# Moving the routing of two token tiles within the attention schedule, releasing an expert weight load earlier, and combining the two expert results per token on TensorE in the tail

A Trainium2 kernel in raw Bass, reviewed for correctness before it was run.

## The reference

~~~python
import math, functools
import jax, jax.numpy as jnp
from jax import lax
import numpy as np
D_MODEL = 1024
BATCH = 1
SEQ = 128
DEPTH = 1
DEC_BATCH = 1
DEC_SEQ = 512
PAST_LEN = 128
GRID_W = 64
H_ATT = 8
HEAD_DIM = 64
D_ATT = H_ATT * HEAD_DIM
D_HYENA = 512
D_MIX = D_ATT + D_HYENA
D_IN = 3 * D_ATT + 3 * D_HYENA
NA_ROWS = 8
NA_COLS = 16
Q_BLOCK = 128
SHORT_CONV = 3
FILTER_BANDS = 16
EMB_DIM = 1 + 2 * FILTER_BANDS
FILTER_FF = 64
DECAY_TARGET = 1e-2
FAST_DECAY_PCT = 0.3
SLOW_DECAY_PCT = 1.5
MIN_DECAY = math.log(DECAY_TARGET) / SLOW_DECAY_PCT
MAX_DECAY = math.log(DECAY_TARGET) / FAST_DECAY_PCT
N_GROUPS = 4
EXPERTS_PER_GROUP = 4
N_EXPERTS = N_GROUPS * EXPERTS_PER_GROUP
TOP_K = 2
D_EXPERT = 512
N_MOD = 6
EPS = 1e-6
NEG_INF = -1e30
kernel_name = "hybrid_na_hyena_hmoe_diffusion_step"
f32 = jnp.float32
def rms_norm(x, g):
    xf = x.astype(f32)
    y = xf * lax.rsqrt(jnp.mean(xf * xf, axis=-1, keepdims=True) + EPS)
    return (y * g.astype(f32)).astype(x.dtype)
def ada_mod(cond, w, b):
    m = jax.nn.silu(cond) @ w + b
    m = m.reshape(cond.shape[0], N_MOD, 1, D_MODEL)
    return tuple(m[:, i] for i in range(N_MOD))
def split_projection(proj):
    B, L, _ = proj.shape
    q, k, v, hy = jnp.split(proj, [D_ATT, 2 * D_ATT, 3 * D_ATT], axis=-1)
    shp = (B, L, H_ATT, HEAD_DIM)
    return q.reshape(shp), k.reshape(shp), v.reshape(shp), hy
def context_attention(q, k, v):
    B, S, H, Dh = q.shape
    nb = S // Q_BLOCK
    qb = (q * (Dh ** -0.5)).reshape(B, nb, Q_BLOCK, H, Dh).transpose(1, 0, 2, 3, 4)
    def block(qi):
        s = jnp.einsum('bqhd,bkhd->bhqk', qi, k).astype(f32)
        p = jax.nn.softmax(s, axis=-1).astype(v.dtype)
        return jnp.einsum('bhqk,bkhd->bqhd', p, v)
    o = lax.map(block, qb)
    return o.transpose(1, 0, 2, 3, 4).reshape(B, S, H * Dh)
def neighbourhood_attention(q, k, v, k_ctx, v_ctx, rpb):
    B, L, H, Dh = q.shape
    rows = L // GRID_W
    kh = min(NA_ROWS, rows)
    r = np.arange(rows)
    rs = np.clip(r - kh // 2, 0, rows - kh)
    row_idx = rs[:, None] + np.arange(kh)[None, :]
    col = np.arange(GRID_W)
    cs = np.clip(col - NA_COLS // 2, 0, GRID_W - NA_COLS)
    col_mask = (col[None, :] >= cs[:, None]) & (col[None, :] < cs[:, None] + NA_COLS)
    dr = row_idx - r[:, None] + NA_ROWS - 1
    dc = np.clip(col[None, :] - col[:, None] + NA_COLS - 1, 0, 2 * NA_COLS - 2)
    qg = (q * (Dh ** -0.5)).reshape(B, rows, GRID_W, H, Dh)
    kg = k.reshape(B, rows, GRID_W, H, Dh)[:, row_idx]
    vg = v.reshape(B, rows, GRID_W, H, Dh)[:, row_idx]
    s_lat = jnp.einsum('brqhd,brkwhd->bhrqkw', qg, kg).astype(f32)
    bias = rpb[:, dr[:, None, :, None], dc[None, :, None, :]].astype(f32)
    s_lat = jnp.where(col_mask[:, None, :], s_lat + bias[None], NEG_INF)
    s_ctx = jnp.einsum('brqhd,bchd->bhrqc', qg, k_ctx).astype(f32)
    nk = kh * GRID_W
    s = jnp.concatenate([s_lat.reshape(B, H, rows, GRID_W, nk), s_ctx], axis=-1)
    p = jax.nn.softmax(s, axis=-1).astype(v.dtype)
    p_lat = p[..., :nk].reshape(B, H, rows, GRID_W, kh, GRID_W)
    p_ctx = p[..., nk:]
    o = (jnp.einsum('bhrqkw,brkwhd->brqhd', p_lat, vg)
         + jnp.einsum('bhrqc,bchd->brqhd', p_ctx, v_ctx))
    return o.reshape(B, L, H * Dh)
def short_conv(u, w, b):
    L = u.shape[1]
    pad = SHORT_CONV // 2
    up = jnp.pad(u, ((0, 0), (pad, pad), (0, 0)))
    y = b
    for j in range(SHORT_CONV):
        y = y + up[:, j:j + L] * w[j]
    return y
def hyena_filters(L, w1, b1, w2, b2, w3, freq):
    t = jnp.linspace(0.0, 1.0, L, dtype=f32)[:, None]
    w = 2.0 * math.pi * jnp.arange(L, dtype=f32)[:, None] / L
    fb = jnp.linspace(1e-4, FILTER_BANDS - 1, FILTER_BANDS, dtype=f32)[None, :]
    z = jnp.concatenate([t, jnp.cos(fb * w), -jnp.sin(fb * w)], axis=-1)
    fr = freq.astype(f32)
    h = jnp.sin(fr * (z @ w1.astype(f32) + b1.astype(f32)))
    h = jnp.sin(fr * (h @ w2.astype(f32) + b2.astype(f32)))
    h = h @ w3.astype(f32)
    deltas = jnp.abs(jnp.linspace(MIN_DECAY, MAX_DECAY, D_HYENA, dtype=f32))
    decay = jnp.exp(-t * deltas[None, :])
    return h[:, :D_HYENA] * decay, h[:, D_HYENA:] * decay
def bidirectional_long_conv(u, h_fwd, h_bwd):
    L = u.shape[1]
    n = 2 * L
    two_sided = jnp.concatenate([h_fwd, jnp.zeros((1, D_HYENA), f32), h_bwd[1:][::-1]], axis=0)
    U = jnp.fft.rfft(u, n=n, axis=1)
    K = jnp.fft.rfft(two_sided, n=n, axis=0)
    return jnp.fft.irfft(U * K[None], n=n, axis=1)[:, :L]
def hyena_mixer(hy, lp):
    L = hy.shape[1]
    uc = short_conv(hy, lp['conv_w'], lp['conv_b'])
    x0, x1, v = jnp.split(uc, 3, axis=-1)
    z = (v * x1).astype(f32)
    h_fwd, h_bwd = hyena_filters(L, lp['filt_w1'], lp['filt_b1'], lp['filt_w2'],
                                 lp['filt_b2'], lp['filt_w3'], lp['filt_freq'])
    y = bidirectional_long_conv(z, h_fwd, h_bwd) + z * lp['hyena_skip'].astype(f32)
    return (y * x0.astype(f32)).astype(hy.dtype)
def hier_moe(h, lp):
    B, L, D = h.shape
    xt = h.reshape(B * L, D)
    g_prob = jax.nn.softmax((xt @ lp['router_grp_w']).astype(f32) + lp['router_grp_b'].astype(f32), axis=-1)
    g_idx = jnp.argmax(g_prob, axis=-1)
    g_w = jnp.take_along_axis(g_prob, g_idx[:, None], axis=-1)
    e_logit = ((xt @ lp['router_exp_w']).astype(f32) + lp['router_exp_b'].astype(f32))
    e_logit = e_logit.reshape(-1, N_GROUPS, EXPERTS_PER_GROUP)
    e_logit = jnp.take_along_axis(e_logit, g_idx[:, None, None], axis=1)[:, 0]
    e_prob = jax.nn.softmax(e_logit, axis=-1)
    top_w, top_i = lax.top_k(e_prob, TOP_K)
    top_w = top_w / jnp.sum(top_w, axis=-1, keepdims=True)
    expert_id = g_idx[:, None] * EXPERTS_PER_GROUP + top_i
    combine = jnp.sum(jax.nn.one_hot(expert_id, N_EXPERTS, dtype=f32) * (g_w * top_w)[..., None], axis=1)
    hid = jax.nn.silu(jnp.einsum('td,edf->tef', xt, lp['w_gate'])) * jnp.einsum('td,edf->tef', xt, lp['w_up'])
    hid = hid * combine[..., None].astype(hid.dtype)
    out = jnp.einsum('tef,efd->td', hid, lp['w_down'])
    return out.reshape(B, L, D)
def trunk_layer(x, cond, lp, attend):
    sh1, sc1, gt1, sh2, sc2, gt2 = ada_mod(cond, lp['w_ada'], lp['b_ada'])
    h = rms_norm(x, lp['norm1_g']) * (1.0 + sc1) + sh1
    q, k, v, hy = split_projection(h @ lp['w_in'])
    att = attend(q, k, v)
    hyo = hyena_mixer(hy, lp)
    merged = jnp.concatenate([rms_norm(att, lp['gnorm_att']), rms_norm(hyo, lp['gnorm_hyena'])], axis=-1)
    x = x + gt1 * (merged @ lp['w_out'])
    h2 = rms_norm(x, lp['norm2_g']) * (1.0 + sc2) + sh2
    x = x + gt2 * hier_moe(h2, lp)
    return x, k, v
def setup_inputs(seed: int = 0) -> dict:
    key = jax.random.key(seed)
    ks = jax.random.split(key, 40)
    nrm = lambda k, shape, s: jax.random.normal(k, shape, f32) * s
    return {
        'x_prompt': nrm(ks[0], (BATCH, SEQ, D_MODEL), 1.0),
        'x_sample': nrm(ks[1], (DEC_BATCH, DEC_SEQ, D_MODEL), 1.0),
        'cache_k': nrm(ks[2], (DEC_BATCH, DEPTH, PAST_LEN, H_ATT, HEAD_DIM), 1.0),
        'cache_v': nrm(ks[3], (DEC_BATCH, DEPTH, PAST_LEN, H_ATT, HEAD_DIM), 1.0),
        'c': nrm(ks[4], (DEC_BATCH, D_MODEL), 1.0),
        'c_ctx': nrm(ks[5], (D_MODEL,), 1.0),
        'w_ada': nrm(ks[6], (DEPTH, D_MODEL, N_MOD * D_MODEL), 0.5 * D_MODEL ** -0.5),
        'b_ada': nrm(ks[7], (DEPTH, N_MOD * D_MODEL), 0.05),
        'norm1_g': 1.0 + nrm(ks[8], (DEPTH, D_MODEL), 0.02),
        'w_in': nrm(ks[9], (DEPTH, D_MODEL, D_IN), D_MODEL ** -0.5),
        'rpb': nrm(ks[10], (DEPTH, H_ATT, 2 * NA_ROWS - 1, 2 * NA_COLS - 1), 0.5),
        'conv_w': nrm(ks[11], (DEPTH, SHORT_CONV, 3 * D_HYENA), SHORT_CONV ** -0.5),
        'conv_b': nrm(ks[12], (DEPTH, 3 * D_HYENA), 0.02),
        'filt_w1': nrm(ks[13], (DEPTH, EMB_DIM, FILTER_FF), EMB_DIM ** -0.5),
        'filt_b1': nrm(ks[14], (DEPTH, FILTER_FF), 0.02),
        'filt_w2': nrm(ks[15], (DEPTH, FILTER_FF, FILTER_FF), FILTER_FF ** -0.5),
        'filt_b2': nrm(ks[16], (DEPTH, FILTER_FF), 0.02),
        'filt_w3': nrm(ks[17], (DEPTH, FILTER_FF, 2 * D_HYENA), FILTER_FF ** -0.5),
        'filt_freq': 1.0 + nrm(ks[18], (DEPTH, FILTER_FF), 0.1),
        'hyena_skip': nrm(ks[19], (DEPTH, D_HYENA), 1.0),
        'gnorm_att': 1.0 + nrm(ks[20], (DEPTH, D_ATT), 0.02),
        'gnorm_hyena': 1.0 + nrm(ks[21], (DEPTH, D_HYENA), 0.02),
        'w_out': nrm(ks[22], (DEPTH, D_MIX, D_MODEL), D_MIX ** -0.5),
        'norm2_g': 1.0 + nrm(ks[23], (DEPTH, D_MODEL), 0.02),
        'router_grp_w': nrm(ks[24], (DEPTH, D_MODEL, N_GROUPS), D_MODEL ** -0.5),
        'router_grp_b': nrm(ks[25], (DEPTH, N_GROUPS), 0.01),
        'router_exp_w': nrm(ks[26], (DEPTH, D_MODEL, N_EXPERTS), D_MODEL ** -0.5),
        'router_exp_b': nrm(ks[27], (DEPTH, N_EXPERTS), 0.01),
        'w_gate': nrm(ks[28], (DEPTH, N_EXPERTS, D_MODEL, D_EXPERT), D_MODEL ** -0.5),
        'w_up': nrm(ks[29], (DEPTH, N_EXPERTS, D_MODEL, D_EXPERT), D_MODEL ** -0.5),
        'w_down': nrm(ks[30], (DEPTH, N_EXPERTS, D_EXPERT, D_MODEL), D_EXPERT ** -0.5),
        'final_g': 1.0 + nrm(ks[31], (D_MODEL,), 0.02),
    }
def reference(x_prompt, x_sample, cache_k, cache_v, c, c_ctx,
              w_ada, b_ada, norm1_g, w_in, rpb, conv_w, conv_b,
              filt_w1, filt_b1, filt_w2, filt_b2, filt_w3, filt_freq, hyena_skip,
              gnorm_att, gnorm_hyena, w_out, norm2_g,
              router_grp_w, router_grp_b, router_exp_w, router_exp_b,
              w_gate, w_up, w_down, final_g):
    xp = x_prompt
    xs = x_sample
    k_states = []
    v_states = []
    for l in range(DEPTH):
        lp = {
            'w_ada': w_ada[l], 'b_ada': b_ada[l], 'norm1_g': norm1_g[l], 'w_in': w_in[l],
            'conv_w': conv_w[l], 'conv_b': conv_b[l],
            'filt_w1': filt_w1[l], 'filt_b1': filt_b1[l], 'filt_w2': filt_w2[l],
            'filt_b2': filt_b2[l], 'filt_w3': filt_w3[l], 'filt_freq': filt_freq[l],
            'hyena_skip': hyena_skip[l], 'gnorm_att': gnorm_att[l], 'gnorm_hyena': gnorm_hyena[l],
            'w_out': w_out[l], 'norm2_g': norm2_g[l],
            'router_grp_w': router_grp_w[l], 'router_grp_b': router_grp_b[l],
            'router_exp_w': router_exp_w[l], 'router_exp_b': router_exp_b[l],
            'w_gate': w_gate[l], 'w_up': w_up[l], 'w_down': w_down[l],
        }
        xp, k_ctx_new, v_ctx_new = trunk_layer(xp, c_ctx[None, :], lp, context_attention)
        k_states.append(k_ctx_new)
        v_states.append(v_ctx_new)
        attend_lat = functools.partial(neighbourhood_attention, k_ctx=cache_k[:, l],
                                       v_ctx=cache_v[:, l], rpb=rpb[l])
        xs, _, _ = trunk_layer(xs, c, lp, attend_lat)
    y_prompt = rms_norm(xp, final_g)
    y_sample = rms_norm(xs, final_g)
    new_k = jnp.stack(k_states, axis=1)
    new_v = jnp.stack(v_states, axis=1)
    return (y_prompt, y_sample, new_k, new_v)
_drawn_inputs = setup_inputs
def setup_inputs(seed=0):
    import zlib
    import numpy as np
    out = dict(_drawn_inputs(seed))
    spreads = {}
    factors = {'norm1_g': 3.099,
     'conv_b': 5.926,
     'filt_b1': 5.33,
     'filt_b2': 3.489,
     'gnorm_att': 8.0,
     'gnorm_hyena': 8.0,
     'norm2_g': 4.809,
     'router_grp_b': 8.0,
     'router_exp_b': 8.0,
     'final_g': 22.686,
     'cache_k': 8.0,
     'cache_v': 8.0,
     'rpb': 8.0}
    for name, (base, spread) in spreads.items():
        noise = np.random.default_rng([zlib.crc32(name.encode()), seed]).standard_normal(out[name].shape)
        drawn = base * np.exp(spread * noise) if base else spread * noise
        out[name] = __import__('jax').numpy.asarray(drawn.astype(out[name].dtype))
    for name, factor in factors.items():
        out[name] = (out[name] * factor).astype(out[name].dtype)
    return out
~~~

## The kernel before

This version passed the check below.

Parts that the change does not touch are left out, as marked.

~~~python
import math
from contextlib import ExitStack
import numpy as np
import concourse.bass as bass
from concourse import mybir
F32 = mybir.dt.float32
F16 = mybir.dt.float16
F32R = mybir.dt.float32r
I32 = mybir.dt.int32
U32 = mybir.dt.uint32
ALU = mybir.AluOpType
ACT = mybir.ActivationFunctionType
AX = mybir.AxisListType.X
P = 128
D = 1024
KT = D // P
LAT, CTX = 512, 128
TOK = LAT + CTX
NT = TOK // P
CT = NT - 1
H, DH = 8, 64
CH = 512
CB = CH // P
GRID_W, NA_ROWS, NA_COLS = 64, 8, 16
ROWS = LAT // GRID_W
FF, EMB = 64, 33
NG, EPG = 4, 4
NE = NG * EPG
FE = 512
EPS = 1e-6
TWO_PI = 2.0 * math.pi
ROUND = 1.5 * 2.0 ** 23
PI_A = float(np.float32(6.28125))
PI_B = float(np.float32(np.float32(1.9353071795e-3) * 1.0))
PI_B = float(np.floor(PI_B * 2 ** 22) / 2 ** 22)
PI_C = float(np.float32(TWO_PI - PI_A - PI_B))
CAP = 128
BASE = 2048
QW = 1024
HALVES = 2
WQ, WK, WV, WX0, WX1, WVH = range(6)
HY = [WVH, WX1, WX0]
ADA_GROUPS, ADA_PARTS = 3, 4
AW = 2048
QUAD = 32
def key_tiles(b):
    return [t for t in (b - 1, b, b + 1) if 0 <= t < CT] if b < CT else []
PAIRS = H // 2
def heads(v):
    return 2 * v, 2 * v + 1
STEPS = PAIRS * NT + 9
FILL = {2: [("wh", 0, 0)], 3: [("wh", 1, 0)], 4: [("wh", 2, 0)], 5: [("wh", 3, 0)], 6: [("wh", 0, 1)],
        7: [("wa", 0, 0)], 8: [("wa", 0, 1)], 9: [("wh", 1, 1)], 10: [("wh", 2, 1)], 11: [("wa", 1, 0)],
        12: [("wa", 1, 1), ("h2", 0)], 13: [("wh", 3, 1)], 14: [("wh", 4, 0)], 15: [("wa", 2, 0)],
        16: [("wa", 2, 1), ("h2", 1)], 17: [("wh", 4, 1)], 19: [("wa", 3, 0)], 20: [("wa", 3, 1), ("h2", 2)],
        21: [("wa", 4, 0)], 22: [("wa", 4, 1), ("h2", 3)], 28: [("h2", 4)]}
SUMS = [f for v in range(STEPS) for f in FILL.get(v, ()) if f[0] != "h2"]
LATE_STEP = PAIRS * NT + 1
ADDED = {f: i + 1 for i, f in enumerate(SUMS)}
def fillers_out(v):
    if v == LATE_STEP:
        return []
    return (FILL[v - 1] if v == LATE_STEP + 1 else []) + FILL.get(v, [])
def stat_of(v):
    return v // PAIRS - 1 if v > PAIRS and v % PAIRS == 2 and v // PAIRS <= NT else None
def psum_jobs():
    jobs = []
    turn = [0, 0]
    def add(name, eng, bank=None):
        if bank is None:
            bank = turn[0] % 6
            turn[0] += 1
        jobs.append((name, bank, eng))
    for layer in range(2):
        for i in range(2):
            add((f"mlp{layer + 1}", i), "dve")
        if layer == 0:
            add(("ckT",), "act")
    for t in range(NT):
        for d in range(2):
            add(("filt", t, d), "dve")
    for kt in range(2):
        for par in (1, 0):
            for ri in range(2):
                add(("kf", kt, ri, par), "act" if par else "dve")
            if (kt, par) == (0, 0):
# ... lines 87 to 123 left out
    for t in range(NT):
        add(("V", t), "act")
    add(("ada", 2), "dve", 7)
    add(("nk",), "act")
    for v in range(-1, STEPS):
        if v + 1 < PAIRS * NT:
            for u in heads(v + 1):
                add(("s", u), "dve", u % 2)
        if stat_of(v) is not None:
            add(("ast", stat_of(v)), "dve", 7)
        for f in FILL.get(v, ()):
            if f[0] == "h2":
                for g in range(2):
                    add(("h2T", f[1], g), "act", 5 + turn[1] % 2)
                    turn[1] += 1
                add(("rt", f[1]), "dve", 7)
            else:
                add(f, "dve", 5 + turn[1] % 2)
                turn[1] += 1
        if 1 <= v <= PAIRS * NT and v % PAIRS == 0:
            add(("o", v // PAIRS - 1), "dve", 4)
        if 0 <= v < PAIRS * NT:
            for u in heads(v):
                add(("pt", u), "act", 2 + u % 2)
    add(("rank",), "dve", 7)
    add(("total",), "dve", 6)
    return jobs
JOBS = psum_jobs()
JOB = {name: i for i, (name, _, _) in enumerate(JOBS)}
ORD = {}
LATER = {("ast", NT - 1): ("wa", NT - 1, 0)}
for _name, _bank, _eng in JOBS:
    if _name not in LATER.values():
        for _n in (_name, LATER.get(_name)):
            if _n is not None:
                ORD[_n] = 1 + sum(1 for n in ORD if JOBS[JOB[n]][2] == _eng)
LOADS = [(("ada", 0, 0), 0), (("ada", 0, 1), 1), (("ada", 0, 2), 2), (("ada", 0, 3), 3), (("win", WVH), 0),
# ... lines 161 to 163 left out
CHUNKS = [c for c, _ in LOADS]
IN_SLOT = [s for _, s in LOADS]
NRING = 4
NCH = len(CHUNKS)
CHUNK = {c: i for i, c in enumerate(CHUNKS)}
ARRIVED = [16 * IN_SLOT[:i + 1].count(IN_SLOT[i]) for i in range(NCH)]
ESLOTS = 6
ESLOT = [1, 2, 0, 3, 4, 5]
PROJ = [(w, CHUNK[("win", w)]) for w in HY + [WQ, WK, WV]]
WIN_KB = [[167, 171, 140, 125], [182, 186, 190, 194], [167, 171, 140, 178],
          [188, 192, 167, 171], [178, 182, 188, 192], [0, 4, 8, 12]]
HYROW = range(3)
HALF = LAT // 2
FRONT = 3 * P
# ... lines 178 to 191 left out
LAST_JOB = last_jobs()
def program(nc, a, outs):
    ctx = ExitStack()
    with ctx:
        def sb(name, shape, dt=F32):
            return ctx.enter_context(nc.sbuf_tensor(name, shape, dt))
        def sem(name):
            return ctx.enter_context(nc.semaphore(name))
        bank = [ctx.enter_context(nc.psum_tensor(f"bank{i}", [P, 512], F32)) for i in range(8)]
        KB = 256
        def part(name, kb, shape, dt=F32R):
            if not kb:
                with nc.sbuf_tensor(name, shape, dt) as t:
                    return t
            with nc.sbuf_tensor(name + "_before", [P, int(kb * KB)], F32), nc.sbuf_tensor(name, shape, dt) as t:
# ... lines 207 to 211 left out
        WP = [[part(f"WP{c}{r}", kb, [P, QW]) for r, kb in enumerate(kbs)] for c, kbs in enumerate(WIN_KB)]
        WH = part("WH", 128, [P, HALVES, 4, QW])
        slot_kb = [0, 16, 32, 48, 164, 180]
        slot = [part(f"slot{i}", kb, [P, 4 * QW], F32)[:, :] for i, kb in enumerate(slot_kb)]
        WL = [part(f"WL{i}", kb, [P, 4, QW]) for i, kb in enumerate(slot_kb)]
# ... lines 217 to 237 left out
        UW = 644
# ... lines 239 to 243 left out
        SD = at(0, 2, 2, 2, CH)
# ... lines 245 to 251 left out
        V = at(114.25, NT, CH)
# ... lines 253 to 256 left out
        PT = at(8, 2, 4, P)
# ... lines 258 to 265 left out
        wtmp = at(167, 2, 512)
        h2 = at(56, 2, D)
        h2T = at(12, KT, P)
        sq_out = at(102, 512).bitcast(mybir.dt.bfloat16)
        xg = at(84, 2, D)
        hid = at(104, FE)
        sil = at(106, FE)
        yout = at(108, 2, D)
        gt2 = at(116, 2, D)
        fg = at(124, D)
        yab = at(0, NT, 2, D)
        sqd = at(147, D)
        ident = sb("ident", [P, P])
        b_buf = [at(176, 512), at(186, 512), at(186, 512)]
        mrow = [at(134, 512), at(145, 512), at(145, 512)]
        g2row = at(196, 512)
        ckT = sb("ckT", [P, CB, P])
        craw = at(102, CH)
        cv = at(165, CH)
        cond = sb("cond", [P, KT, 2])
        scond = sb("scond", [P, KT, QUAD])
        mcol = sb("mcol", [P, 2, KT, 2])
        g1c = sb("g1c", [P, KT])
        cwb = sb("cwb", [P, 3, CB, 4])
        chn = sb("chn", [P, 3, CB])
# ... lines 291 to 298 left out
        A = sb("assigned_to", [P, NT, NE], F16)
# ... lines 300 to 311 left out
        R = at(151, 16, NT, NE)
# ... lines 313 to 319 left out
        m_dram = nc.dram_tensor("m_scratch", [2, 6 * D], F32).ap()
        h2_dram = nc.dram_tensor("h2_scratch", [TOK, D], F32).ap()
        y_dram = nc.dram_tensor("y_scratch", [2 * TOK, D], F32).ap()
# ... lines 323 to 362 left out
        g2_done = sem("gain2_done")
        gather_go = sem("gather_go")
        sel_ok, idx_full, idx_ok = sem("sel_ok"), sem("idx_full"), sem("idx_ok")
        xg_in = [sem("xg_in0"), sem("xg_in1")]
        high_ok = [sem(f"weight_high_ok_{w}") for w in ("gate", "up", "down")]
        low_ok = [sem(f"weight_low_ok_{w}") for w in ("gate", "up", "down")]
        used = [sem(f"weight_used_{w}") for w in ("gate", "up", "down")]
        xgT_full, xh_ok, xl_ok = sem("xgT_full"), sem("xgT_high_ok"), sem("xgT_low_ok")
        sil_ok, hid_ok = sem("silu_ok"), sem("hid_ok")
        hidT_full, hh_ok, hl_ok = sem("hidT_full"), sem("hidT_high_ok"), sem("hidT_low_ok")
        y_out = [sem("y_out0"), sem("y_out1")]
        yab_in = [[sem(f"results_in{t}{k}") for k in range(2)] for t in range(NT)]
        f_a, sidx_ok, dest_ok = sem("first_weighted"), sem("scatter_idx_ok"), sem("dest_ok")
        g2row_in, pn_ok = sem("g2row_in"), sem("probs_normed")
        x1_sq = sem("x1_squared")
        osq_ok, osum_ok, hsum_ok = sem("osq_ok"), sem("osum_ok"), sem("hsum_ok")
        stores_ok = sem("stores_ok")
        strip_ok = sem("strip_ok")
        y_cpA, y_cpD = sem("y_copied_act"), sem("y_copied_dve")
        f_cmb, f_rt, f_ok, f_out = sem("f_cmb"), sem("f_rt"), sem("f_ok"), sem("f_out")
        def full(eng, *name):
            eng.wait_ge(pe_full, JOB[name] + 1)
            return bank[JOBS[JOB[name]][1]]
        def have(eng, *name):
            eng.wait_ge(drained[JOBS[JOB[name]][2]], ORD[name])
# ... lines 388 to 413 left out
        def wait_pv(eng, u):
            if u % H == H - 1:
                full(eng, "o", u // H)
            else:
                eng.wait_ge(pv_ok, u // H * (H - 1) + u % H + 1)
        def turned_h2(act, b):
            for g in range(2):
                bk = full(act, "h2T", b, g)
# ... lines 422 to 436 left out
        def _(sp):
# ... lines 438 to 472 left out
                sp.dma_start(slot[ESLOT[3 * s + j]].rearrange("p (k n) -> p k n", n=n), src)\
                  .then_inc(ew_in[3 * s + j], 16)
            def load_expert(e, s, ended):
                for j in range(3):
                    load_weights(j, e, s, ended)
            full(sp, *LAST_JOB[-1])
            for j in range(2):
                load_weights(j, 0, 0)
            full(sp, "rt", NT - 1)
            load_weights(2, 0, 0)
            sp.wait_ge(h2_out[0], 16 * 3)
            sp.wait_ge(h2_out[1], 16 * 2)
            for s in range(2):
                sp.wait_ge(xg_in[s], 16)
            for j in range(3):
                load_weights(j, 1, 1)
            def ahead(e, s):
                for j in range(2):
                    load_weights(j, e, s, e - 1)
            ahead(2, 0)
            with sp.Fori(1, pairs - 1) as i:
                ahead(i * 2 + 1, 1)
                load_weights(2, i * 2, 0, i * 2 - 1)
                ahead(i * 2 + 2, 0)
                load_weights(2, i * 2 + 1, 1, i * 2)
            ahead(NE - 1, 1)
# ... lines 499 to 509 left out
            for t in range(NT):
                for k in range(2):
                    sp.dma_start(yab[:, t, k], table[:, t, k]).then_inc(yab_in[t][k], 16)
            for t in range(NT):
                sp.wait_ge(f_ok, t + 1)
# ... lines 515 to 518 left out
        def _(pool):
# ... lines 520 to 570 left out
            def store_h2(b):
                pool.wait_ge(h2_ok, 2 * b + 2)
                pool.dma_start(h2_dram[b * P:(b + 1) * P, :], h2[:, b % 2, :]).then_inc(h2_out[b % 2], 16)
            for u in range(3):
                bias(u)
# ... lines 576 to 596 left out
            def gather(n, s):
# ... lines 598 to 600 left out
                pool.indirect_dma_start(out=xg[:, s, :], out_offset=None, in_=h2_dram,
                                        in_offset=bass.IndirectOffsetOnAxis(ap=idx[:, s, 0:1].bitcast(U32), axis=0),
                                        bounds_check=TOK - 1, oob_is_err=False)\
                    .then_inc(xg_in[s], 16)
            def scatter(n, s):
                pool.wait_ge(sidx_ok, n + 1)
                pool.wait_ge(y_cpA, n + 1)
                pool.wait_ge(y_cpD, n + 1)
# ... lines 609 to 639 left out
        def _(act):
# ... lines 641 to 670 left out
            for t in range(NT):
                act.activation(xn[:, t, :], x[:, t, :], ACT.Copy, scale=ss[:, 2, t:t + 1]).then_inc(xn_ok, 1)
            for kt in range(2):
                for ri in range(2):
# ... lines 675 to 752 left out
            def hyena_gain():
# ... lines 754 to 757 left out
                for cb in range(CB):
                    act.activation(hyoT[:, cb, :], hyoT[:, cb, :], ACT.Copy, scale=chn[:, 1, cb:cb + 1]).then_inc(hg_ok, 1)
            for ch, dst, scale in (("q", QT, -DH ** -0.5), ("k", KTt, 1.0)):
                for cb in range(CB):
# ... lines 762 to 786 left out
            have(act, "nk")
            act.dma_start(outs["v"], V[:, CT, :]).then_inc(kv_out, 16)
            act.dma_start(outs["k"], nkb).then_inc(kv_out, 16)
            act.wait_ge(g2_done, 1)
# ... lines 791 to 808 left out
            def x1_square(b):
                act.wait_ge(wt2_ok, ADDED[("wa", b, 1)] if b < NT - 1 else len(SUMS) - 2)
                if b == NT - 1:
                    act.wait_ge(x1_ok, 2)
                act.activation(sq_out, x[:, b, :], ACT.Square, scale=1.0 / 32.0,
                               accum_out=ss[:, 0, b:b + 1]).then_inc(x1_sq, 1)
            act.wait_ge(hrt, 1)
            act.activation(ss[:, 6, :], ss[:, 5, :], ACT.Sqrt, scale=1.0 / CH, bias=epsb[:, :]).then_inc(hy_rt, 1)
            for v in range(-1, STEPS):
                if v + 1 < PAIRS * NT:
                    for u in heads(v + 1):
                        exps(u)
                b = v // PAIRS - 1
                if v > PAIRS and v % PAIRS == 1:
                    if b < NT:
                        att_squares(b)
                    if 0 <= b - 1 < NT:
                        x1_square(b - 1)
                if v > PAIRS and v % PAIRS == 2 and 0 <= b - 1 < NT:
                    act.wait_ge(x1_sq, b)
                    act.activation(ss[:, 1, b - 1:b], ss[:, 0, b - 1:b], ACT.Sqrt, bias=epsb[:, :]).then_inc(n_rt, 1)
                if stat_of(v) is not None:
                    have(act, "ast", b)
                    act.activation(ss[:, 4, b:b + 1], ss[:, 3, b:b + 1], ACT.Sqrt, scale=1.0 / CH, bias=epsb[:, :])\
                        .then_inc(att_rt, 1)
                for f in FILL.get(v, ()):
                    if f[0] == "h2":
                        turned_h2(act, f[1])
                if 0 <= v < PAIRS * NT:
                    for u in heads(v):
                        probs_turned(u)
            act.wait_ge(route_e, 1)
            act.activation(R[:, 1, :, 0:NG], R[:, 0, :, 0:NG], ACT.Exp).then_inc(route_a, 1)
            act.wait_ge(route_e, 2)
            act.activation(R[:, 9, :, 0:1], R[:, 8, :, 0:1], ACT.Exp).then_inc(route_a, 1)
            def high_parts(w, n, s, freed, count, quarters=range(4)):
                act.wait_ge(ew_in[3 * s + w], (n - s) * 8 + 16)
                for r in quarters:
                    if freed is not None:
                        wait_past(act, freed, count + (r + 1))
                    act.copy(WH[:, high_half(w, s), r, :], quarter(s, w, r)).then_inc(high_ok[w], 1)
            def rows_high(n):
                for g in range(2):
                    act.wait_ge(xgT_full, n * 2 + (g + 1))
                    act.copy(xgTh[:, 4 * g:4 * g + 4, :].rearrange("p a b -> p (a b)"), bank[g][:, :]).then_inc(xh_ok, 1)
            def step(p, i, s, m=None):
                n = (i + p * pairs) * 2 + s
                if m == 0:
                    high_parts(1, n, s, None, 0)
                elif m == 1:
                    high_parts(1, n, s, used[0], (n - 1) * 4)
                elif m != NE:
                    high_parts(1, n, s, used[2], (n - 2) * 4)
                if m != NE:
                    act.wait_ge(used[0], n * 4 + 4)
                    wait_past(act, hid_ok, n)
                    act.activation(sil, bank[2][:, :], ACT.Silu).then_inc(sil_ok, 1)
                if m != 0:
                    act.wait_ge(hidT_full, n)
                    act.copy(hidTh[:, :, :].rearrange("p a b -> p (a b)"), bank[4][:, :]).then_inc(hh_ok, 1)
                    if m != NE:
                        high_parts(2, n - 1, 1 - s, used[0], n * 4)
# ... lines 871 to 877 left out
                if m != 0:
                    act.wait_ge(used[2], n * 4)
                    wait_past(act, y_out[1 - s], (n - 1 - (1 - s)) * 8)
                    act.copy(yout[:, 1 - s, 0:512], bank[5][:, :]).then_inc(y_cpA, 1)
            full(act, "rt", NT - 1)
            act.wait_ge(h2_out[0], 16 * 3)
            act.wait_ge(h2_out[1], 16 * 2)
            def one_pass(p):
                wait_past(act, used[2], p * (NE * 4))
                high_parts(0, p * NE, 0, None, 0)
                rows_high(p * NE)
                act.wait_ge(route_ok, 1)
                expert_steps(act, p, step)
            one_pass(0)
            v = act.value_load(over[0:1, 0:1])
            with act.If(v > 0):
                with act.Fori(1, NT) as p:
                    one_pass(p)
            for t in range(NT + 1):
                if t < NT:
                    act.wait_ge(yab_in[t][0], 16)
                    act.activation(yab[:, t, 0], yab[:, t, 0], ACT.Copy, scale=wts[:, 0, t:t + 1]).then_inc(f_a, 1)
                if t > 0:
                    q = t - 1
                    act.wait_ge(f_cmb, t)
                    link(act.activation(sqd, x[:, q, :], ACT.Square, scale=1.0 / 32.0, accum_out=ss[:, 0, q:q + 1]))
                    act.activation(ss[:, 1, q:q + 1], ss[:, 0, q:q + 1], ACT.Sqrt, bias=epsb[:, :]).then_inc(f_rt, 1)
        @block.vector
        def _(dve):
            n_chain = [0]
            def link(ins):
                n_chain[0] += 1
                ins.then_inc(dve_chain, 1)
                dve.wait_ge(dve_chain, n_chain[0])
            dve.memset(epsb[:, :], EPS).then_inc(consts_ok, 1)
            dve.wait_ge(in_mlp, 16)
            def ada(g):
# ... lines 915 to 920 left out
                if g == 2:
                    dve.wait_ge(g2row_in, 16)
                    have(dve, "ada", g)
                    rows = slice(0, 2 * QUAD)
                    dve.scalar_tensor_tensor(out=m[rows], in0=m[rows], scalar=1.0, in1=g2row[rows], op0=ALU.add, op1=ALU.mult)\
                       .then_inc(g2_done, 1)
# ... lines 927 to 1078 left out
            def scores(u):
# ... lines 1080 to 1085 left out
                else:
                    dve.wait_ge(tm_ok, CT * H)
                drain(dve.tensor_tensor_reduce(sc[:, u % 4, 0:n], b[:, 0:n], Tm[:, u % 3, 0:n], 1.0, 3.0e38,
                                               ALU.add, ALU.min, nmx[:, u % 4:u % 4 + 1]), "s", u)
# ... lines 1090 to 1115 left out
            def modulated(b):
                c = b // CT
                dve.wait_ge(wt2_ok, ADDED[("wa", b, 1)] if b < NT - 1 else len(SUMS) - 2)
                if b == NT - 1:
                    dve.wait_ge(x1_ok, 2)
# ... lines 1121 to 1126 left out
                for g in range(2):
                    cols = slice(g * 512, (g + 1) * 512)
                    dve.scalar_tensor_tensor(out=h2[:, b % 2, cols], in0=h2[:, b % 2, cols], scalar=ss[:, 2, b:b + 1],
                                             in1=SH2[c][:, cols], op0=ALU.mult, op1=ALU.add).then_inc(h2_ok, 1)
            def logits(b):
                bk = full(dve, "rt", b)
                drain(dve.tensor_tensor(lg[:, b, :], bk[:, 0:NG + NE], rb[:, :], ALU.add), "rt", b)
            def weighted(f):
                kind, b, n = f
                i = ADDED[f]
# ... lines 1137 to 1141 left out
                drain(dve.scalar_tensor_tensor(out=w, in0=bk[:, :], scalar=rsh[:, 1 if kind == "wh" else 0, b:b + 1],
                                               in1=gt1[:, b // CT, cols], op0=ALU.mult, op1=ALU.mult), *f)
                if i > len(SUMS) - 2:
                    have(dve, *f)
# ... lines 1146 to 1151 left out
            for v in range(-1, STEPS):
                if v + 1 < PAIRS * NT:
                    for u in heads(v + 1):
                        scores(u)
                b = v // PAIRS - 1
                if b == NT - 1 and v % PAIRS == 2:
                    modulated(b - 1)
                if stat_of(v) is not None:
                    stat(b)
                if v + 1 < PAIRS * NT:
                    for u in heads(v + 1):
                        normed(u)
                if stat_of(v) is not None:
                    dve.wait_ge(att_rt, b + 1)
                    link(dve.reciprocal(rsh[:, 0, b:b + 1], ss[:, 4, b:b + 1]))
                if v > PAIRS and v % PAIRS == 1 and b < NT:
                    out_sums(b)
                if v > PAIRS and v % PAIRS == 2 and 0 <= b - 1 < NT and b != NT - 1:
                    if b == 1:
                        dve.wait_ge(g2_in, 32)
                        dve.wait_ge(sh2_in, 32)
                    modulated(b - 1)
                for f in fillers_out(v):
                    if f[0] == "h2":
                        logits(f[1])
                    else:
                        weighted(f)
                if 1 <= v <= PAIRS * NT and v % PAIRS == 0:
                    out_tile(b)
            have(dve, "rt", NT - 1)
            def r4(i):
                return R[:, i, :, 0:NG]
            def r1(i):
                return R[:, i, :, 0:1]
            def over4(v):
                return v.broadcast_to([P, NT, NG])
            def first_max(val, mx, out, tmp, low):
                link(dve.tensor_reduce(mx, val, AX, ALU.max))
                link(dve.tensor_tensor(out, val, over4(mx), ALU.is_equal))
                link(dve.scalar_tensor_tensor(out=tmp, in0=out, scalar=-float(NG),
                                              in1=iota[:, 0:NG].unsqueeze(1).broadcast_to([P, NT, NG]),
                                              op0=ALU.mult, op1=ALU.add))
# ... lines 1194 to 1220 left out
            def slots_of(n, e, s):
                wait_past(dve, idx_full, n - 1)
                dve.tensor_copy(pair[:, s, :, 1:2], dest[:, :, bass.ds(e, 1)]).then_inc(dest_ok, 1)
                dve.tensor_tensor(sel[:, s], iota[:, 1:P + 1].unsqueeze(1).broadcast_to([P, NT, P]),
                                  rankm[:, :, bass.ds(e, 1)].broadcast_to([P, NT, P]), ALU.is_equal).then_inc(sel_ok, 1)
            def numbers(n, s):
                dve.wait_ge(idx_full, n + 1)
                wait_past(dve, xg_in[s], (n - s) * 8)
                dve.tensor_scalar(idx[:, s, :], bank[7][:, 0:2], float(BASE), None, ALU.add).then_inc(idx_ok, 1)
            def keep_rows(n, s):
                dve.wait_ge(idx_ok, n + 1)
                wait_past(dve, y_out[s], (n - s) * 8)
                dve.tensor_copy(sidx[:, s:s + 1], idx[:, s, 1:2]).then_inc(sidx_ok, 1)
            def rows_low(n):
                for g in range(2):
# ... lines 1236 to 1245 left out
            def step(p, i, s, m=None):
# ... lines 1247 to 1261 left out
                if m != NE:
                    dve.wait_ge(used[1], n * 4 + 4)
                    dve.wait_ge(sil_ok, n + 1)
                    wait_past(dve, hidT_full, n)
                    dve.tensor_tensor(hid, sil, bank[3][:, :], ALU.mult).then_inc(hid_ok, 1)
                following = m is None or m + 1 < NE
                if following:
# ... lines 1269 to 1273 left out
                if more:
                    dve.wait_ge(sidx_ok, n + 1)
                    numbers(n + 2, s)
                if following:
# ... lines 1278 to 1280 left out
                if m != 0:
                    dve.wait_ge(used[2], n * 4)
                    wait_past(dve, y_out[1 - s], (n - 1 - (1 - s)) * 8)
                    dve.tensor_copy(yout[:, 1 - s, 512:1024], bank[6][:, :]).then_inc(y_cpD, 1)
            def rest_of_routing():
                dve.wait_ge(route_a, 2)
# ... lines 1287 to 1289 left out
                link(dve.reciprocal(r1(2), r1(2)))
                w1 = wts[:, 0, :].unsqueeze(2)
                link(dve.tensor_tensor(w1, r1(2), r1(5), ALU.mult))
                link(dve.tensor_tensor(wts[:, 1, :].unsqueeze(2), w1, r1(9), ALU.mult))
                bk = full(dve, "total")
                drain(dve.tensor_reduce(R[:, 12, 0, 0:1], bk[:, 0:NE], AX, ALU.max), "total")
# ... lines 1296 to 1305 left out
                low_parts(0, p * NE, 0)
                rows_low(p * NE)
                expert_steps(dve, p, step)
            one_pass(0, rest_of_routing)
            v = dve.value_load(over[0:1, 0:1])
            with dve.If(v > 0):
                with dve.Fori(1, NT) as p:
                    dve.tensor_scalar(rankm[:, :, :], rankm[:, :, :], -float(CAP), None, ALU.add).then_inc(shifted, 1)
                    dve.wait_ge(shifted, p)
                    one_pass(p)
            dve.wait_ge(tail_in, 48)
            for t in range(NT + 1):
                if t < NT:
                    dve.wait_ge(f_a, t + 1)
                    dve.wait_ge(yab_in[t][1], 16)
                    first, second = yab[:, t, 0], yab[:, t, 1]
                    link(dve.scalar_tensor_tensor(out=second, in0=second, scalar=wts[:, 1, t:t + 1], in1=first,
                                                  op0=ALU.mult, op1=ALU.add))
                    link(dve.tensor_tensor(second, second, gt2[:, t // CT, :], ALU.mult))
                    dve.tensor_tensor(x[:, t, :], x[:, t, :], second, ALU.add).then_inc(f_cmb, 1)
                if t > 0:
                    q = t - 1
                    dve.wait_ge(f_rt, q + 1)
                    link(dve.reciprocal(ss[:, 2, q:q + 1], ss[:, 1, q:q + 1]))
                    dve.scalar_tensor_tensor(out=x[:, q, :], in0=x[:, q, :], scalar=ss[:, 2, q:q + 1], in1=fg,
                                             op0=ALU.mult, op1=ALU.mult).then_inc(f_ok, 1)
        @block.tensor
        def _(pe):
            def open_bank(*name):
                j = JOB[name]
                prev = [q for q in range(j) if JOBS[q][1] == JOBS[j][1]]
                if prev:
                    have(pe, *JOBS[prev[-1]][0])
                return bank[JOBS[j][1]]
            def close(ins):
                ins.then_inc(pe_full, 1)
# ... lines 1342 to 1345 left out
            def chunk(c):
                i = CHUNK[c]
                pe.wait_ge(chunk_in[IN_SLOT[i]], ARRIVED[i])
                return slot[IN_SLOT[i]]
            def turn(out, src):
                return pe.transpose(out, src, ident[:, :])
            pe.wait_ge(consts_ok, 2)
            def ada(g, part):
                W = chunk(("ada", g, part)).rearrange("p (k n) -> p k n", n=AW)
                b = open_bank("ada", g) if part == 0 else bank[7]
                for k in range(2):
                    for q in range(4):
# ... lines 1358 to 1424 left out
            context("kfp", (s_flt[:, CT, :], d_flt[:, CT, :]))
            def products(out, l, r, first, last):
                for i, (u, v) in enumerate(((0, 0), (0, 1), (1, 0))):
                    ins = pe.matmul(out, l[u], r[v], start=first and i == 0, stop=last and i == 2)
# ... lines 1429 to 1487 left out
            F = chunk(("tables",)).rearrange("p (d a b t k) -> p d a b t k", d=2, a=2, b=2, k=HALF)
# ... lines 1489 to 1568 left out
            def att_stat(b):
                bk = open_bank("ast", b)
                pe.wait_ge(osum_ok, b + 1)
                close(pe.matmul(bk[:, b:b + 1], osum[:, b % 2, :], ones[:, 0:1], start=True, stop=True))
            def route(b):
                for g in range(2):
                    pe.wait_ge(h2_ok, 2 * b + g + 1)
                    bk = open_bank("h2T", b, g)
                    for j in range(4):
                        ins = turn(bk[:, j * P:(j + 1) * P], h2[:, b % 2, (4 * g + j) * P:(4 * g + j + 1) * P])
                    close(ins)
                have(pe, "h2T", b, 1)
                bk = open_bank("rt", b)
                close(group(bk[:, 0:NG + NE], [(h2T[:, k, :], rw[:, k, :]) for k in range(KT)]))
            def mixed(f):
                kind, b, n = f
                W = chunk(("wout", n)).rearrange("p (k n) -> p k n", n=512)
                src, k0 = (attT, 0) if kind == "wa" else (hyoT, CB)
                if kind == "wa":
                    pe.wait_ge(att_ok, b + 1)
                bk = open_bank(*f)
# ... lines 1590 to 1592 left out
            for v in range(-1, STEPS):
                if v + 1 < PAIRS * NT:
                    scores(v + 1)
                if stat_of(v) is not None:
                    att_stat(stat_of(v))
                for f in FILL.get(v, ()):
                    if f[0] == "h2":
                        route(f[1])
                    else:
                        mixed(f)
                if 1 <= v <= PAIRS * NT:
                    values(v - 1)
                if 0 <= v < PAIRS * NT:
                    for u in heads(v):
                        turn_probs(u)
            pe.wait_ge(assigned, 1)
            bk = open_bank("rank")
            pe.matmul(bk[:, 0:NT * NE], tri[:, :], A[:, :, :].rearrange("p t e -> p (t e)"), start=True, stop=False)
            for q in range(NT - 1):
                ins = pe.matmul(bk[:, (q + 1) * NE:NT * NE], ones16[:, :],
                                A[:, q, :].unsqueeze(1).broadcast_to([P, NT - 1 - q, NE]), start=False, stop=q == NT - 2)
            close(ins)
            have(pe, "rank")
            def numbers(n, s):
                pe.wait_ge(dest_ok, n + 1)
                pe.wait_ge(sel_ok, n + 1)
                wait_past(pe, idx_ok, n)
                group(bank[7][:, 0:2], [(sel[:, s, t, :], pair[:, s, t, :]) for t in range(NT)]).then_inc(idx_full, 1)
            def turn_rows(n, s):
                pe.wait_ge(xg_in[s], (n - s) * 8 + 16)
                wait_past(pe, xl_ok, n * 2)
                for g in range(2):
                    for j in range(4):
                        ins = turn(bank[g][:, j * P:(j + 1) * P], xg[:, s, (4 * g + j) * P:(4 * g + j + 1) * P])
                    ins.then_inc(xgT_full, 1)
            def step(p, i, s, m=None):
# ... lines 1629 to 1651 left out
                if m != 0:
# ... lines 1653 to 1655 left out
                    for f in range(FE // P):
                        pe.wait_ge(low_ok[2], (n - 1) * 4 + (f + 1))
                        for half in range(2):
                            cols = slice(half * 512, (half + 1) * 512)
                            ins = products(bank[5 + half][:, :], (hidTh[:, f, :], hidTl[:, f, :]),
                                           (WH[:, high_half(2, 1 - s), f, cols], WL[ESLOT[3 * (1 - s) + 2]][:, f, cols]),
                                           f == 0, f == 3)
                        ins.then_inc(used[2], 1)
            def turn_hidden(n):
                pe.wait_ge(hid_ok, n)
                wait_past(pe, hl_ok, n - 1)
                for f in range(FE // P):
                    ins = turn(bank[4][:, f * P:(f + 1) * P], hid[:, f * P:(f + 1) * P])
                ins.then_inc(hidT_full, 1)
            def one_pass(p):
                for s in range(2):
                    numbers(p * NE + s, s)
                if isinstance(p, int):
                    bk = open_bank("total")
                    close(group(bk[:, 0:NE], [(ones16[:, :], A[:, t, :]) for t in range(NT)]))
                turn_rows(p * NE, 0)
                have(pe, "total")
                expert_steps(pe, p, step)
            one_pass(0)
            pe.wait_ge(route_ok, 1)
            v = pe.value_load(over[0:1, 0:1])
            with pe.If(v > 0):
                with pe.Fori(1, NT) as p:
                    one_pass(p)
def constants():
    f = np.float32
    feats, decs = [], []
    lo, hi = math.log(1e-2) / 1.5, math.log(1e-2) / 0.3
    deltas = np.abs(np.linspace(lo, hi, CH))
    fb = np.linspace(1e-4, 15, 16)[:, None]
    for L in (LAT, CTX):
        t = np.linspace(0.0, 1.0, L)[None, :]
        w = 2.0 * np.pi * np.arange(L)[None, :] / L
        if L == LAT:
            order = np.r_[0:L:2, 1:L:2]
            t, w = t[:, order], w[:, order]
        feats.append(np.concatenate([t, np.cos(fb * w), -np.sin(fb * w)], axis=0))
# ... lines 1698 to 1720 left out
    return {
        "zf": np.concatenate(feats, 1).astype(f), "dec": np.concatenate(decs, 0).astype(f),
        "dft": dft.astype(f), "dftp": dftp.astype(f), "maskb": maskb.astype(f),
        "iota": np.tile(np.arange(P + 1, dtype=np.float16), (P, 1)),
        "tid": (np.arange(NT)[None, :] * P + np.arange(P)[:, None] - BASE).astype(np.float16),
    }
def kernel(**inp):
# ... lines 1728 to 1745 left out
    net[0:FF, TOK + FF:TOK + 3 * FF] = np.tile(g["filt_w2"][0], (1, 2))
    net[:, TOK + 3 * FF:TOK + 3 * FF + 3] = np.tile(np.stack([g["filt_b1"][0], g["filt_b2"][0], g["filt_freq"][0]], 1), (2, 1))
    arrays = {
# ... lines 1749 to 1756 left out
        "net": net, "w3": np.tile(np.concatenate([g["filt_w3"][0][:, :CH], g["filt_w3"][0][:, CH:]], 0), (1, 2)),
# ... lines 1758 to 1764 left out
    for name, v in arrays.items():
        v = np.ascontiguousarray(v)
        sent["in_" + name] = v
        a[name] = nc.dram_tensor("in_" + name, v.shape, mybir.dt.from_np(v.dtype), kind="ExternalInput").ap()
    shapes = {"y": (TOK, D), "k": (CTX, CH), "v": (CTX, CH)}
    outs = {n: nc.dram_tensor("out_" + n, s, F32, kind="ExternalOutput").ap() for n, s in shapes.items()}
# ... lines 1771 to 1777 left out
~~~

## The change

The change shortens three stretches of the kernel. Routing of tile 2 now comes behind the last attention values, and the logits of tile 3 are drained only after the last tile has been modulated, so neither delays the critical chain. The load of expert 1's weights waits for the first gather only. In the tail, tiles 1 to 4 are combined on TensorE: the slot weights are laid on diagonal matrices, two matmuls per half row accumulate in PSUM, and VectorE only applies the gate and adds the residual.

~~~diff
--- before.py
+++ after.py
@@ -51,10 +51,11 @@
 STEPS = PAIRS * NT + 9
 FILL = {2: [("wh", 0, 0)], 3: [("wh", 1, 0)], 4: [("wh", 2, 0)], 5: [("wh", 3, 0)], 6: [("wh", 0, 1)],
         7: [("wa", 0, 0)], 8: [("wa", 0, 1)], 9: [("wh", 1, 1)], 10: [("wh", 2, 1)], 11: [("wa", 1, 0)],
         12: [("wa", 1, 1), ("h2", 0)], 13: [("wh", 3, 1)], 14: [("wh", 4, 0)], 15: [("wa", 2, 0)],
-        16: [("wa", 2, 1), ("h2", 1)], 17: [("wh", 4, 1)], 19: [("wa", 3, 0)], 20: [("wa", 3, 1), ("h2", 2)],
+        16: [("wa", 2, 1), ("h2", 1)], 17: [("wh", 4, 1)], 19: [("wa", 3, 0)], 20: [("wa", 3, 1)],
         21: [("wa", 4, 0)], 22: [("wa", 4, 1), ("h2", 3)], 28: [("h2", 4)]}
+ROUTE_BEHIND_VALUES = {PAIRS * NT: 2}
 SUMS = [f for v in range(STEPS) for f in FILL.get(v, ()) if f[0] != "h2"]
 LATE_STEP = PAIRS * NT + 1
 ADDED = {f: i + 1 for i, f in enumerate(SUMS)}
 def fillers_out(v):
@@ -70,8 +71,13 @@
         if bank is None:
             bank = turn[0] % 6
             turn[0] += 1
         jobs.append((name, bank, eng))
+    def add_route(b):
+        for g in range(2):
+            add(("h2T", b, g), "act", 5 + turn[1] % 2)
+            turn[1] += 1
+        add(("rt", b), "dve", 7)
     for layer in range(2):
         for i in range(2):
             add((f"mlp{layer + 1}", i), "dve")
         if layer == 0:
@@ -132,17 +138,16 @@
         if stat_of(v) is not None:
             add(("ast", stat_of(v)), "dve", 7)
         for f in FILL.get(v, ()):
             if f[0] == "h2":
-                for g in range(2):
-                    add(("h2T", f[1], g), "act", 5 + turn[1] % 2)
-                    turn[1] += 1
-                add(("rt", f[1]), "dve", 7)
+                add_route(f[1])
             else:
                 add(f, "dve", 5 + turn[1] % 2)
                 turn[1] += 1
         if 1 <= v <= PAIRS * NT and v % PAIRS == 0:
             add(("o", v // PAIRS - 1), "dve", 4)
+        if v in ROUTE_BEHIND_VALUES:
+            add_route(ROUTE_BEHIND_VALUES[v])
         if 0 <= v < PAIRS * NT:
             for u in heads(v):
                 add(("pt", u), "act", 2 + u % 2)
     add(("rank",), "dve", 7)
@@ -274,8 +279,9 @@
         gt2 = at(116, 2, D)
         fg = at(124, D)
         yab = at(0, NT, 2, D)
         sqd = at(147, D)
+        wdiag = at(84, NT - 1, 2, P)
         ident = sb("ident", [P, P])
         b_buf = [at(176, 512), at(186, 512), at(186, 512)]
         mrow = [at(134, 512), at(145, 512), at(145, 512)]
         g2row = at(196, 512)
@@ -371,9 +377,10 @@
         sil_ok, hid_ok = sem("silu_ok"), sem("hid_ok")
         hidT_full, hh_ok, hl_ok = sem("hidT_full"), sem("hidT_high_ok"), sem("hidT_low_ok")
         y_out = [sem("y_out0"), sem("y_out1")]
         yab_in = [[sem(f"results_in{t}{k}") for k in range(2)] for t in range(NT)]
-        f_a, sidx_ok, dest_ok = sem("first_weighted"), sem("scatter_idx_ok"), sem("dest_ok")
+        f_a, f_mul, f_sum = sem("first_weighted"), sem("sum_gated"), sem("sum_full")
+        wdiag_ok, sidx_ok, dest_ok = sem("slot_weights_on_diagonals"), sem("scatter_idx_ok"), sem("dest_ok")
         g2row_in, pn_ok = sem("g2row_in"), sem("probs_normed")
         x1_sq = sem("x1_squared")
         osq_ok, osum_ok, hsum_ok = sem("osq_ok"), sem("osum_ok"), sem("hsum_ok")
         stores_ok = sem("stores_ok")
@@ -481,10 +488,9 @@
             full(sp, "rt", NT - 1)
             load_weights(2, 0, 0)
             sp.wait_ge(h2_out[0], 16 * 3)
             sp.wait_ge(h2_out[1], 16 * 2)
-            for s in range(2):
-                sp.wait_ge(xg_in[s], 16)
+            sp.wait_ge(xg_in[0], 16)
             for j in range(3):
                 load_weights(j, 1, 1)
             def ahead(e, s):
                 for j in range(2):
@@ -833,8 +839,10 @@
                         .then_inc(att_rt, 1)
                 for f in FILL.get(v, ()):
                     if f[0] == "h2":
                         turned_h2(act, f[1])
+                if v in ROUTE_BEHIND_VALUES:
+                    turned_h2(act, ROUTE_BEHIND_VALUES[v])
                 if 0 <= v < PAIRS * NT:
                     for u in heads(v):
                         probs_turned(u)
             act.wait_ge(route_e, 1)
@@ -892,12 +900,16 @@
             v = act.value_load(over[0:1, 0:1])
             with act.If(v > 0):
                 with act.Fori(1, NT) as p:
                     one_pass(p)
+            for t in range(1, NT):
+                for k in range(2):
+                    act.activation(wdiag[:, t - 1, k, :], ident[:, :], ACT.Copy,
+                                   scale=wts[:, k, t:t + 1]).then_inc(wdiag_ok, 1)
             for t in range(NT + 1):
-                if t < NT:
-                    act.wait_ge(yab_in[t][0], 16)
-                    act.activation(yab[:, t, 0], yab[:, t, 0], ACT.Copy, scale=wts[:, 0, t:t + 1]).then_inc(f_a, 1)
+                if t == 0:
+                    act.wait_ge(yab_in[0][0], 16)
+                    act.activation(yab[:, 0, 0], yab[:, 0, 0], ACT.Copy, scale=wts[:, 0, 0:1]).then_inc(f_a, 1)
                 if t > 0:
                     q = t - 1
                     act.wait_ge(f_cmb, t)
                     link(act.activation(sqd, x[:, q, :], ACT.Square, scale=1.0 / 32.0, accum_out=ss[:, 0, q:q + 1]))
@@ -1170,15 +1182,19 @@
                     if b == 1:
                         dve.wait_ge(g2_in, 32)
                         dve.wait_ge(sh2_in, 32)
                     modulated(b - 1)
+                    if b == NT:
+                        logits(NT - 2)
                 for f in fillers_out(v):
-                    if f[0] == "h2":
+                    if f[0] != "h2":
+                        weighted(f)
+                    elif f[1] != NT - 2:
                         logits(f[1])
-                    else:
-                        weighted(f)
                 if 1 <= v <= PAIRS * NT and v % PAIRS == 0:
                     out_tile(b)
+                if v in ROUTE_BEHIND_VALUES:
+                    logits(ROUTE_BEHIND_VALUES[v])
             have(dve, "rt", NT - 1)
             def r4(i):
                 return R[:, i, :, 0:NG]
             def r1(i):
@@ -1314,16 +1330,24 @@
                     dve.wait_ge(shifted, p)
                     one_pass(p)
             dve.wait_ge(tail_in, 48)
             for t in range(NT + 1):
-                if t < NT:
-                    dve.wait_ge(f_a, t + 1)
-                    dve.wait_ge(yab_in[t][1], 16)
-                    first, second = yab[:, t, 0], yab[:, t, 1]
-                    link(dve.scalar_tensor_tensor(out=second, in0=second, scalar=wts[:, 1, t:t + 1], in1=first,
+                if t == 0:
+                    dve.wait_ge(f_a, 1)
+                    dve.wait_ge(yab_in[0][1], 16)
+                    first, second = yab[:, 0, 0], yab[:, 0, 1]
+                    link(dve.scalar_tensor_tensor(out=second, in0=second, scalar=wts[:, 1, 0:1], in1=first,
                                                   op0=ALU.mult, op1=ALU.add))
-                    link(dve.tensor_tensor(second, second, gt2[:, t // CT, :], ALU.mult))
-                    dve.tensor_tensor(x[:, t, :], x[:, t, :], second, ALU.add).then_inc(f_cmb, 1)
+                    link(dve.tensor_tensor(second, second, gt2[:, 0, :], ALU.mult))
+                    dve.tensor_tensor(x[:, 0, :], x[:, 0, :], second, ALU.add).then_inc(f_cmb, 1)
+                elif t < NT:
+                    for h in range(2):
+                        half = slice(h * 512, (h + 1) * 512)
+                        dve.wait_ge(f_sum, 2 * (t - 1) + h + 1)
+                        dve.tensor_tensor(yab[:, t, 0, half], bank[2 * (t - 1) + h][:, :], gt2[:, t // CT, half],
+                                          ALU.mult).then_inc(f_mul, 1)
+                    dve.wait_ge(f_mul, 2 * t)
+                    dve.tensor_tensor(x[:, t, :], x[:, t, :], yab[:, t, 0], ALU.add).then_inc(f_cmb, 1)
                 if t > 0:
                     q = t - 1
                     dve.wait_ge(f_rt, q + 1)
                     link(dve.reciprocal(ss[:, 2, q:q + 1], ss[:, 1, q:q + 1]))
@@ -1601,8 +1625,10 @@
                     else:
                         mixed(f)
                 if 1 <= v <= PAIRS * NT:
                     values(v - 1)
+                if v in ROUTE_BEHIND_VALUES:
+                    route(ROUTE_BEHIND_VALUES[v])
                 if 0 <= v < PAIRS * NT:
                     for u in heads(v):
                         turn_probs(u)
             pe.wait_ge(assigned, 1)
@@ -1681,8 +1707,17 @@
             v = pe.value_load(over[0:1, 0:1])
             with pe.If(v > 0):
                 with pe.Fori(1, NT) as p:
                     one_pass(p)
+            pe.wait_ge(wdiag_ok, 2 * (NT - 1))
+            for t in range(1, NT):
+                for k in range(2):
+                    pe.wait_ge(yab_in[t][k], 16)
+                    for h in range(2):
+                        ins = pe.matmul(bank[2 * (t - 1) + h][:, :], wdiag[:, t - 1, k, :],
+                                        yab[:, t, k, h * 512:(h + 1) * 512], start=(k == 0), stop=(k == 1))
+                        if k == 1:
+                            ins.then_inc(f_sum, 1)
 def constants():
     f = np.float32
     feats, decs = [], []
     lo, hi = math.log(1e-2) / 1.5, math.log(1e-2) / 0.3
~~~

## The check

The check is the build for the chip, then a run in the instruction-level simulator with its race detector on. The run must end, and the outputs must be finite and agree with the reference within bounds. The ways it can end:

A. it passes
B. a data race: two accesses to the same memory (SBUF, PSUM or DRAM) that nothing orders, a PSUM bank conflict among them
C. a semaphore race: a wait that different increments can meet, or an increment or clear that is not ordered with a wait and can change what the wait sees
D. deadlock or hang: instructions wait on each other for ever, whether the build finds the cycle, the simulator stops, or the run times out
E. NaN or inf turns up in an output or on the way
F. wrong values: finite, but they differ from the reference by more than the check allows
G. a read of memory that was never written or still holds another tile's data, or an access out of bounds
H. the build refuses the kernel: no space, an operand or instruction that the hardware rules do not allow, or a check of the builder such as low-precision accumulation
I. the chip stops the program with an error

## The review, before the run

**Schedule, tile 2.** `PAIRS * NT` is 20.
- The job list for v=20 is now `wa(3,1)`, `o(4)`, `h2T(2,0)`, `h2T(2,1)`, `rt(2)`.
- TensorE issues `mixed`, `values(19)`, `route(2)`, so the `pe_full` closes match the list.
- VectorE drains `wa(3,1)`, then `o(4)` in `out_tile(4)`, then `rt(2)`, so the `ORD` counts match.
- ScalarE keeps its place, because `turned_h2(2)` is still its only v=20 work.
- `route(2)` needs `h2_ok` from `modulated(2)`, done at v=18. `values(19)` needs nothing from the route.
- The `turn[1]` sequence is unchanged, so banks 5 and 6 alternate as before.

**Schedule, tile 3.** TensorE still issues `route(3)` at v=22. VectorE skips it in `fillers_out(22)` and drains it at v=26, where b=5.
- `ORD` after `rt(2)` is `ast(4)`, `wa(4,0)`, `wa(4,1)`, `rt(3)`, `rt(4)`. VectorE drains nothing between v=22 and v=26, so the order holds.
- Bank 7 is next opened by `rt(4)` at v=28, which waits for the drain of `rt(3)`.
- `modulated(4)` precedes `logits(3)` and its visible waits do not depend on that drain. `logits(3)` needs only `route(3)`. No cycle appears.

**`sp.wait_ge(xg_in[0], 16)`.** Expert 1's weights fill slots 3, 4 and 5, at 48–64, 164–180 and 180–196 KB.
- `h2` at 56–64 is guarded by both `h2_out` waits and by the `rt(4)` wait.
- Completion of gather 0 puts the routing work before `numbers(0, 0)` ahead of the load.
- Between gathers 0 and 1 the visible code reads only `sel`, `pair` and `idx`. Every expert uses these, so they cannot live in a weight slot.
- TensorE still waits for `xg_in[1]` itself.
- Part of the memory map is not shown, so this place deserves the least trust.

**`wdiag` over `xg`.** `at(84, NT - 1, 2, P)` is 4 KB and covers exactly `xg[:, 0]`.
- Its last reader is `turn_rows` of the pass's second-last expert.
- ScalarE's last step waits `used[2]` at `n * 4`, i.e. 64 after one pass. That comes after those transposes, and they waited for the gather.
- ScalarE has also passed `route_ok`, so `wts` is ready.
- `wdiag_ok` gets 4×2 = 8 increments, and TensorE waits for `2 * (NT - 1)` = 8.

**PSUM in the tail.** Tiles 1 to 4 use banks 0 to 7, each once.
- The last readers of banks 0–4 are covered by the expert handshakes before the final down projection.
- Banks 5 and 6 are read last for `yout`. The chain is `y_cpA`/`y_cpD`, scatter, `y_out`, result load, then `pe.wait_ge(yab_in[t][k], 16)`. The load's scatter waits are in unchanged, hidden lines.
- Bank 7 is read by `numbers`, and `idx_ok` precedes the gather that TensorE waited for.
- Each accumulation starts at k=0 and stops at k=1 in its own bank. VectorE reads only finished banks.

**Counts.** `f_sum` reaches `2 * (t - 1) + h + 1` at exactly the matmul that ends that half. `f_mul` gains two per tile and is awaited at `2 * t`. `f_a` is raised once and awaited at 1. `f_cmb` still rises once per tile, reaching t+1.

**Reuse of `yab[:, t, 0, half]`.** VectorE overwrites it after `f_sum` for that half. The k=0 matmul that read the half was issued earlier on TensorE, whose matmuls complete in order (the Trainium skill, "TensorE: Matmul & The Clock Gate").

**Shapes and numerics.** The stationary operand is diagonal, so its transpose does not matter and the result is w·y per row. N is 512, one bank. `yab` is filled by plain `sp.dma_start` from F32 DRAM; an F32R destination would be a cast, which that queue cannot do, so the operands are F32. A NaN in one row would spread through the zeros, but every token has two scattered results, and the old code needed both finite as well. `gt2[:, t // CT, half]` picks row 1 only for t=4. The VectorE multiply has one PSUM input.

**Build.** Three semaphores are added. Nothing visible suggests the limit is exceeded.

Chances: A 0.87, B 0.05, C 0.01, D 0.02, E 0.01, F 0.02, G 0.01, H 0.01, I 0.00.

Forecast: A

## The result

The version passed the check. It also gave the right result on a Trainium2 chip.

## Which parts matter

Each of these was run through the same check:

- the change without its part at lines 896 to 1181 (from `for t in range(NT + 1):`) of the kernel before: deadlocked ("DeadlockException: Deadlock detected! / simulate(): machine quiescent with 8 timeline(s) still parked — deadlock: /   core 0 I-103: parked on SemWait { wait: SyncWait { sync_type: semaphore, id: 104, ant_name: Some("pe_bank_full"), wait_mode: sem_ge_imm, wait_value: Some(215), wait_reg: None }, receive_overhead_ns: 0 }")
- the change without its part at lines 1318 to 1685 (from `if t < NT:`) of the kernel before: deadlocked ("DeadlockException: Deadlock detected! / simulate(): machine quiescent with 22 timeline(s) still parked — deadlock: /   core 0 I-103: parked on SemWait { wait: SyncWait { sync_type: semaphore, id: 104, ant_name: Some("pe_bank_full"), wait_mode: sem_ge_imm, wait_value: Some(215), wait_reg: None }, receive_overhead_ns: 0 }")

## Why

The change has two large parts, a new routing order and a new tail, and one weaker wait on `xg_in`. Each large part spreads over several engines, and the pieces agree.

**Routing of tile 2.** The TensorE code must follow the order of the job list, and the VectorE code the order counted in `ORD`, because `full` waits on `JOB[name] + 1` and `have` on `ORD[name]`.
- `PAIRS * NT` is 20. The list adds `o(4)`, then `add_route(ROUTE_BEHIND_VALUES[v])`.
- TensorE runs `values(v - 1)`, then `route(...)`. VectorE runs `out_tile(b)`, then `logits(...)`.

Both runs with a part left out also lost pieces of the tail, but they deadlocked here, before it. In both, the printed waiter is on `pe_bank_full`. In the code shown that semaphore is raised by `close`, which the visible tail does not use, so some numbered PSUM job was still unfinished.

- Without lines 896 to 1181, VectorE loses `logits(2)`. On TensorE, `route(2)` at v=20 precedes `att_stat(4)` at v=22. There `open_bank("ast", 4)` waits for the drain of the previous bank-7 job, `rt(2)`. VectorE has drained only up to `o(4)`. The next drain it still executes is `ast(4)`, which needs TensorE to fill that job first. Each waits for the other.
- Without lines 1318 to 1685, TensorE loses `route(2)`. ScalarE's `turned_h2(act, 2)` at v=20 waits for `h2T(2,0)`, and VectorE's `logits(2)` waits for `rt(2)`. TensorE goes on to `mixed` for `wa(4,0)` at v=21. Its bank follows `h2T(2,0)` in the alternation of banks 5 and 6, so `open_bank` waits for ScalarE to drain a job that was never filled.

These chains are read from the code. The printed I-103 with value 215 is not tied to a line.

**Late logits of tile 3.** `modulated(4)` writes `h2` half 0 before `logits(3)`. The last earlier transposes of that half were those of `route(2)`, and VectorE itself passed `full(dve, "rt", 2)` at v=20. `rt(4)` opens bank 7 only after `rt(3)` is drained, and the other late VectorE work that `route(4)` waits for is `modulated(4)`, which comes first. Requiring `rt(4)` before draining `rt(3)` would close a cycle (not run).

**Diagonals over gathered rows.** `wdiag` covers 84 to 88 KB, exactly `xg[:, 0]`. ScalarE writes it after its last step has waited `used[2]` at `n * 4`, which comes after the transposes that read those rows. `pe.wait_ge(wdiag_ok, 2 * (NT - 1))` waits for 8, and ScalarE gives 4×2.

**PSUM in the tail.** `bank[2 * (t - 1) + h]` uses each of the eight banks once, so `start=(k == 0)` clears no other open group. `pe.wait_ge(yab_in[t][k], 16)` puts the matmuls after the result loads. Those have to follow the scatters (their waits are in lines left out), and the scatters wait for `y_cpA` and `y_cpD`, the copies out of banks 5 and 6. Without that wait VectorE's copy out of bank 6 could still be running, and `yab` could be stale (not run).

**Combining.** `f_sum` is raised only at k=1, in the order `2 * (t - 1) + h + 1` expects. Raising it at k=0 as well would let VectorE read half a sum (not run). The product overwrites `yab[:, t, 0, half]` only after that half's second matmul has ended, and thus after the first.

**Not settled.** The reduced runs stopped before the tail, so no run isolates the combine, `wdiag` or the weaker `xg_in[0]` wait. For these the passing run, the chip run and the code stand. Several waits and part of the memory map lie in lines left out.

## On a chip

The check's race detector looks for PSUM bank conflicts, but a simulator pass is not a run under real timing. Two engines that meet in one bank and quadrant on a chip raise an error status and can leave wrong data, by the Trainium skill ("PSUM — Partial Sum Buffer"). Here the version also gave the right result on a Trainium2 chip, and the code gives each half row of tiles 1 to 4 its own bank with VectorE waiting on `f_sum`. How many chip runs or interleavings that covers is not shown.

## The review in hindsight

The forecast was right. The deciding step was matching the three orders for v=20, "the `pe_full` closes match the list" and "the `ORD` counts match". The two reduced runs, read with the code, show how much that step carries: each lacked one engine's share of the routing move, besides pieces of the tail, and deadlocked before the tail. The other useful step was tracing banks 5 and 6 through "`y_cpA`/`y_cpD`, scatter, `y_out`, result load", though the load's waits are in lines left out, as the review says.

There are small gaps. The review did not treat the reuse of `h2` half 0 by `modulated(4)`, now ahead of `logits(3)`. VectorE's own earlier wait for `rt(2)` closes it for TensorE's transposes; a wait for the store of that half by `store_h2` is not in the lines shown. Nor did it treat `h2T`, a single buffer: ScalarE rewrites it only after `full` on a job numbered behind the previous `rt`, which was its last reader. "The last readers of banks 0–4 are covered by the expert handshakes" was stated without naming each handshake, though the visible `hid_ok` wait in `turn_hidden` closes banks 2 and 3.

The place it trusted least, the `xg_in[0]` wait, gave no trouble in the passing run. No run isolates it.

## What to carry to other kernels

When work moves within a schedule whose waits are numbered from a job list, check that the producer still follows the list's order and that each consumer still drains in the order counted for it. Both reduced runs, each with one engine's share of the move and pieces of the tail missing, deadlocked. Where a tail reuses all the PSUM banks, check that every earlier reader of each bank is done and that no two accumulation groups are open at once in one bank and quadrant, since by the Trainium skill ("PSUM — Partial Sum Buffer") the first matmul of a group clears written-bits over the whole bank on the quadrants it writes. A run with a part left out that stops early says nothing about the code behind the stop.
